# A change to a kernel

A Trainium2 kernel in Tile for eight cores. Each change is traced through the code before it is run; then its result is given, and at the end why.

## The inputs

From the reference program:

~~~python
D_MODEL = 1024
BATCH = 1
SEQ = 512
DEPTH = 2
N_MIXERS = 2
SSD_EXPAND = 2
D_INNER = SSD_EXPAND * D_MODEL
HEAD_DIM = 64
N_SSD_HEADS = D_INNER // HEAD_DIM
N_SSD_GROUPS = 4
HEADS_PER_GROUP = N_SSD_HEADS // N_SSD_GROUPS
D_STATE = 128
SSD_CONV = 4
CHUNK = 128
D_XBC = D_INNER + 2 * N_SSD_GROUPS * D_STATE
D_IN_PROJ = D_INNER + D_XBC + N_SSD_HEADS
DT_MIN = 1e-3
DT_MAX = 1e-1
A_MIN = 1.0
A_MAX = 16.0
POOL_WINDOWS = (2, 4, 8, 16)
N_POOL_GROUPS = len(POOL_WINDOWS)
POOL_GROUP_DIM = D_MODEL // N_POOL_GROUPS
D_FF = 2816
FFN_CONV = 3
EPS = 1e-6
kernel_name = 'hybrid_ssd_pool_convffn_trunk'
~~~

The reference program's inputs, by name, type and shape, before any split over the cores:

~~~text
x: bfloat16 [1, 512, 1024]
ssd_w_in: bfloat16 [1, 1024, 5152]
ssd_conv_w: bfloat16 [1, 4, 3072]
ssd_conv_b: bfloat16 [1, 3072]
ssd_dt_bias: bfloat16 [1, 32]
ssd_a_log: bfloat16 [1, 32]
ssd_d: bfloat16 [1, 32]
ssd_norm_w: bfloat16 [1, 2048]
ssd_w_out: bfloat16 [1, 2048, 1024]
pool_w: bfloat16 [1, 4, 256, 256]
pool_scale: bfloat16 [1, 1024]
ffn_w_up: bfloat16 [2, 1024, 5632]
ffn_conv_w: bfloat16 [2, 3, 5632]
ffn_conv_b: bfloat16 [2, 5632]
ffn_w_down: bfloat16 [2, 2816, 1024]
norm_mix_pre: bfloat16 [2, 1024]
norm_mix_post: bfloat16 [2, 1024]
norm_ffn_pre: bfloat16 [2, 1024]
norm_ffn_post: bfloat16 [2, 1024]
~~~

## The kernel

This version passes the check below. Parts that the changes do not touch are left out, as marked.

~~~python
import ml_dtypes
import numpy as np
import concourse.bass as bass
from concourse import mybir
BF = mybir.dt.bfloat16
F32 = mybir.dt.float32
ACT = mybir.ActivationFunctionType
OP = mybir.AluOpType
NH = 2
SEQ, D = 512, 1024
TH = SEQ // NH
TC = TH // 8
NCH = TH // 128
EPS = 1e-6
FB = [(0, 128), (128, 128), (256, 96)]
WINDOWS = (2, 4, 8, 16)
NP = 2
NB = 8 // NP
def input_shard_spec():
    return {
        "ssd_w_out": (None, ("core_a", "core_b", "hbm"), None),
        "ffn_w_down": (None, ("core_a", "core_b", "hbm"), None),
    }
# ... lines 24 to 43 left out
def kernel(tc, ins, outs):
# ... lines 45 to 60 left out
    G = [list(range(8))]
    n_sems = 64
    with tc.sbuf_pool(name="cst", bufs=1) as cp, \
# ... lines 64 to 66 left out
        def mm_tile():
            return mmp.tile([128, 512], F32, name="mm", tag="mm")
        def ms_tile():
            return msp.tile([128, 512], F32, name="ms", tag="ms")
        spid = nc.sync.partition_id()
        gpid = nc.gpsimd.partition_id()
        cb = cp.tile([128, 3, 128], BF, name="cb")
        nc.scalar.dma_start(out=cb[:], in_=c_bf[:, :, :])
        idf = cp.tile([128, 128], F32, name="idf")
        ident, mstrict, mtri = cb[:, 0, :], cb[:, 1, :], cb[:, 2, :]
        nc.scalar.preload_act_table_set("natural_log_exp_and_others")
        TO = NH * TC
        xown = cp.tile([TO, D], BF, name="xown")
        for h in range(NH):
            nc.sync.dma_start(out=xown[TC * h:TC * (h + 1), :], in_=x[0, bass.ds(spid * TC + h * TH, TC), :])
        prow = cp.tile([72, 128], BF, name="prow")
        names = ["norm_mix_pre", "norm_mix_post", "norm_ffn_pre", "norm_ffn_post"]
        nc.scalar.dma_start(out=prow[0:16, :], in_=ins["norm_mix_pre"][:, :].rearrange("l (b p) -> (l b) p", p=128))
        win = cp.tile([128, 8, 772], BF, name="win")
        wi = ins["ssd_w_in"]
        hv = cp.tile([128, 12], BF, name="hv")
        crow = cp.tile([5, 512], BF, name="crow")
        cw, cbi = ins["ssd_conv_w"], ins["ssd_conv_b"]
        def load_in(c0, start, n):
            nc.sync.dma_start(out=win[:, :, c0:c0 + n],
                              in_=wi[0, :, bass.ds(start, n)].rearrange("(k p) c -> p k c", p=128))
        def load_hv(eng, pid, i, nm):
            eng.dma_start(out=hv[:, 4 * i:4 * i + 4], in_=ins[nm][0, bass.ds(pid * 4, 4)].partition_broadcast(128))
        segs = lambda pid: ((0, pid * 256, 256), (256, (pid // 2) * 128 + 2048, 128), (384, (pid // 2) * 128 + 2560, 128))
        apid = nc.scalar.partition_id()
        for c0, st, n in segs(gpid):
            nc.gpsimd.dma_start(out=crow[0:4, c0:c0 + n], in_=cw[0, :, bass.ds(st, n)])
        for c0, st, n in segs(apid):
# ... lines 100 to 109 left out
        nrow = cp.tile([1, 256], BF, name="nrow")
# ... lines 111 to 115 left out
        frow = cp.tile([16, 352], BF, name="frow")
# ... lines 117 to 122 left out
        wout = cp.tile([128, 2, D], BF, name="wout")
        nc.sync.dma_start(out=wout[:], in_=ins["ssd_w_out"][0].rearrange("(k p) c -> p k c", p=128))
        wup, wdn = [], []
        wpool = cp.tile([128, 8, 256], BF, name="wpool")
        bown = cp.tile([TC, NH, 4, TC], BF, name="bown")
        bhalo = cp.tile([128, NH, 4, TC], BF, name="bhalo")
        bprev = cp.tile([128, NH, 4, TC], BF, name="bprev") if NH > 1 else None
        for l in range(2):
            wu = cp.tile([128, 8, 704], BF, name=f"wup{l}")
# ... lines 132 to 136 left out
            wd = cp.tile([128, 3, D], BF, name=f"wdn{l}")
# ... lines 138 to 142 left out
            if l == 0:
                nc.sync.dma_start(out=wpool[:], in_=ins["pool_w"][0].rearrange("g (k p) d -> p (g k) d", p=128))
                nc.sync.dma_start(out=bown[:], in_=c_own[bass.ds(spid, 1)].rearrange("o h p g t -> p (o h) (g t)"))
                nc.sync.dma_start(out=bhalo[:], in_=c_halo[bass.ds(spid, 1)].rearrange("o h p g t -> p (o h) (g t)"))
                if NH > 1:
                    nc.sync.dma_start(out=bprev[:], in_=c_prev[bass.ds(spid, 1)].rearrange("o h p g t -> p (o h) (g t)"))
        onesb = cp.tile([128, 128], BF, name="onesb")
        nc.vector.memset(onesb[:], 1.0)
        mhalf = cp.tile([64, 4], F32, name="mhalf")
        nc.vector.memset(mhalf[:], -0.5)
        onesf = cp.tile([64, 128], F32, name="onesf")
        nc.vector.memset(onesf[:], 1.0)
        pcol = cp.tile([128, 72], F32, name="pcol")
        ccol = cp.tile([128, 4, 5], F32, name="ccol")
        fcol = cp.tile([128, 3, 16], F32, name="fcol")
        W = {"mix_pre": 0, "mix_post": 16, "ffn_pre": 32, "ffn_post": 48, "pool_scale": 64}
        def bcT(ap, n):
            return ap.unsqueeze(2).to_broadcast([ap.shape[0], ap.shape[1], n])
        def wc(nm, l=0):
            o = W[nm] + 8 * l
            return pcol[:, o:o + 8]
        ps = ms_tile()
        pb = ps[:].bitcast(BF)
        nc.tensor.transpose(pb[:, 0:16], prow[0:16, :], ident[0:16, 0:16])
        nc.vector.tensor_copy(pcol[:, 0:16], pb[:, 0:16])
        mixw = pcol[:, 0:8]
        junk = wk.tile([TO, D], BF, name="junk", tag="junk", bufs=1)
        ss = cp.tile([TO, 1], F32, name="ss")
        nc.scalar.activation(junk[:], xown[:], ACT.Square, accum_out=ss[:])
        rs = cp.tile([TO, 1], F32, name="rs")
        nc.scalar.activation(rs[:], ss[:], ACT.Ln, bias=EPS, scale=1.0 / D)
        nc.scalar.activation(rs[:], rs[:], ACT.Exp, scale=-0.5)
        xn = wk.tile([TO, D], BF, name="xn", tag="junk2", bufs=1)
        nc.vector.tensor_scalar(xn[:], xown[:], rs[:, 0:1], None, OP.mult)
        ps = mm_tile()
        pb = ps[:].bitcast(BF)[:, 0:8 * TO].rearrange("p (b t) -> p b t", b=8)
        for b in range(8):
            nc.tensor.transpose(pb[:, b, :], xn[:, 128 * b:128 * (b + 1)], ident[0:TO, 0:TO])
        hown = cp.tile([128, NH, 8, TC], BF, name="hown")
        for h in range(NH):
            nc.vector.tensor_tensor(hown[:, h], pb[:, :, TC * h:TC * h + TC], bcT(mixw, TC), OP.mult)
        ps = mm_tile()
        pb = ps[:].bitcast(BF)[:, 0:8 * TO].rearrange("p (b t) -> p b t", b=8)
        for b in range(8):
            nc.tensor.transpose(pb[:, b, :], xown[:, 128 * b:128 * (b + 1)], ident[0:TO, 0:TO])
        xo = []
        for h in range(NH):
            xx = cp.tile([128, 8, TC], F32, name=f"xo{h}")
            nc.scalar.activation(xx[:], pb[:, :, TC * h:TC * h + TC], ACT.Copy)
            xo.append(xx)
        cdiag = cp.tile([128, 4, 5, 128], BF, name="cdiag")
        dcol = cp.tile([128, 2], F32, name="dcol")
        ddiag = cp.tile([128, 2, 128], BF, name="ddiag")
        fdiag = cp.tile([128, 2, 2, 3, 128], BF, name="fdiag")
        pcomb = cp.tile([128, 8], F32, name="pcomb")
        PE_BLK = [(0, 2), (1, 2)]
        def prep_conv():
            ps = ms_tile()
            pb = ps[:].bitcast(BF)
            for b in range(4):
                nc.tensor.transpose(pb[:, 6 * b:6 * b + 5], crow[0:5, 128 * b:128 * b + 128], ident[0:5, 0:5])
            nc.vector.tensor_copy(ccol[:], pb[:, 0:24].rearrange("p (b j) -> p b j", b=4)[:, :, 0:5])
            for b in range(4):
                for j in range(5):
                    nc.vector.tensor_scalar(cdiag[:, b, j, :], ident, ccol[:, b, j:j + 1], 0.5, OP.mult, OP.mult)
            hd = hv[:, 8:12].rearrange("p (b e) -> p b e", e=2)
            nc.vector.tensor_copy(dcol[0:64, :], hd[0:64, :, 0])
            nc.vector.tensor_copy(dcol[64:128, :], hd[64:128, :, 1])
            for b in range(2):
                nc.vector.tensor_scalar(ddiag[:, b, :], ident, dcol[:, b:b + 1], None, OP.mult)
        def ftap(b, i, l, j, n):
            o = 6 * i + 3 * l + j
            return fcol[0:n, b, o:o + 1]
        def fbias(b, i, l, n):
            o = 12 + 2 * i + l
            return fcol[0:n, b, o:o + 1]
        def prep_rest():
            ps = ms_tile()
            pb = ps[:].bitcast(BF)
            nc.tensor.transpose(pb[:, 0:72], prow[0:72, :], ident[0:72, 0:72])
            nc.vector.tensor_copy(pcol[:, 16:72], pb[:, 16:72])
            ncol = wk.tile([128, 2], F32, name="ncol", tag="ncol")
            for k in range(2):
                nc.tensor.transpose(pb[:, 256 + 2 * k:257 + 2 * k], nrow[0:1, 128 * k:128 * k + 128], ident[0:1, 0:1])
                nc.vector.tensor_copy(ncol[:, k:k + 1], pb[:, 256 + 2 * k:257 + 2 * k])
            for b, (f0, fn) in enumerate(FB):
                nc.tensor.transpose(pb[0:fn, 128 + 16 * b:144 + 16 * b], frow[:, f0:f0 + fn], ident[0:16, 0:16])
                nc.vector.tensor_copy(fcol[0:fn, b, :], pb[0:fn, 128 + 16 * b:144 + 16 * b])
            for l in range(2):
                for q, (i, b) in enumerate(PE_BLK):
                    n = FB[b][1]
                    for j in range(3):
                        nc.vector.tensor_scalar(fdiag[0:n, l, q, j, 0:n], ident[0:n, 0:n], ftap(b, i, l, j, n), None, OP.mult)
            for k in range(2):
                nc.vector.tensor_scalar(wout[:, k, :], wout[:, k, :], ncol[:, k:k + 1], 0.5, OP.mult, OP.mult)
            nc.vector.tensor_tensor(pcomb[:], wc("pool_scale"), wc("mix_post", 1), OP.mult)
        rsv, agv = {}, {}
        shared = []
        for h in range(NH):
            for p in range(NP):
                rt = cp.tile([128, 8, NB, TC], BF, name=f"rs_{h}{p}")
                at = cp.tile([128, 8, NB, TC], BF, name=f"ag_{h}{p}")
                for st in ("in", "mix", "f0", "f1"):
                    rsv[st, h, p] = rt
                    agv[st, h, p] = at
                shared += [rt[:], at[:]]
        ssr, hrv, fin = [], [], []
        for h in range(NH):
            a = cp.tile([TC, 8, 1], F32, name=f"ssr{h}")
            b_ = cp.tile([128, D], BF, name=f"hr{h}")
            c = nc.dram_tensor(f"fin{h}", [8 * TC, D], BF)
# ... lines 254 to 257 left out
        with tc.collective(replica_groups=G, shared_outs=shared, sems=n_sems) as cc:
            si = [0]
            def nsem():
                si[0] += 1
                return cc.sems[si[0] - 1]
            def send(dst, src, **kw):
                s = nsem()
                n = cc.remote_dma_broadcast_einops(dst, src, remote_sem=s, **kw)
                return (s, n, dst)
            def wait(hd_):
                s, n, dst = hd_
                cc.wait_inc(s, n, acquire=[dst])
            def P(d):
                return ("pe", d)
            def L(d):
                return ("lat", d)
            def stat(sq):
                p1 = ms_tile()
                for b in range(8):
                    nc.tensor.matmul(p1[0:TC, 0:1], sq[:, b, :], onesb[:, 0:1], start=b == 0, stop=b == 7)
                sb = wk.tile([TC, 1], F32, name="st_s", tag="st_s")
                nc.vector.tensor_scalar(sb[:], p1[0:TC, 0:1], 1.0 / D, EPS, OP.mult, OP.add)
                r = wk.tile([TC, 1], BF, name="st_r", tag="st_r")
                nc.gpsimd.tensor_tensor(r[:], sb[:], mhalf[0:TC, 0:1], OP.pow)
                yield L(1.3)
                p2 = ms_tile()
                nc.tensor.matmul(p2[:, 0:TC], r[:, 0:1].to_broadcast([TC, 128]), ident[0:TC, 0:TC], start=True, stop=True)
                return p2[:, 0:TC].unsqueeze(1)
            def postnorm(h, S, w, sq_src=None, out_bf=None):
                sq = wk.tile([128, 8, TC], BF, name="sq", tag="sq", bufs=3)
                nc.scalar.activation(sq[:], S if sq_src is None else sq_src, ACT.Square)
                mw = wk.tile([128, 8, TC], F32, name="mw", tag="mw", bufs=4)
                nc.vector.tensor_tensor(mw[:], S, bcT(w, TC), OP.mult)
                yield L(0.5)
                r = yield from stat(sq)
                nc.vector.tensor_tensor(mw[:], mw[:], r.to_broadcast([128, 8, TC]), OP.mult)
                dst = xo[h] if out_bf is None else out_bf
                nc.vector.tensor_tensor(dst[:], xo[h][:], mw[:], OP.add)
            def prenorm(h, w, out, pieces):
                sq = wk.tile([128, 8, TC], BF, name="sq2", tag="sq", bufs=3)
                nc.scalar.activation(sq[:], xo[h][:], ACT.Square)
                xw = wk.tile([128, 8, TC], F32, name="xw", tag="mw", bufs=4)
                nc.vector.tensor_tensor(xw[:], xo[h][:], bcT(w, TC), OP.mult)
                yield L(1.2)
                r = yield from stat(sq)
                n = 8 // pieces
                for p in range(pieces):
                    S_ = slice(n * p, n * p + n)
                    nc.vector.tensor_tensor(out[:, S_], xw[:, S_], r.to_broadcast([128, n, TC]), OP.mult)
            def rs_piece(st, h, p, src):
                return send(rsv[st, h, p][:], src[:], rearrange="R p S f g -> S p R f g")
            def evac(b, dst, ps):
                sv = ps[:, 0:TH].rearrange("p (s t) -> p s t", s=8)
                if b % 2 == 0:
                    nc.scalar.activation(dst, sv, ACT.Copy)
                else:
                    nc.vector.tensor_copy(dst, sv)
            def rs_send(st, h, lhs, rhs, early):
                K = len(rhs)
                hs = []
                for p in range(NP):
                    src = wk.tile([128, 8, NB, TC], BF, name="rssrc", tag="rssrc", bufs=4)
                    pss = []
                    e = early if p == 0 else 0
                    if e:
                        for b in range(NB):
                            ps = mm_tile()
                            pss.append(ps)
                            for k in range(e):
                                nc.tensor.matmul(ps[:, 0:TH], lhs(k, NB * p + b), rhs[k], start=k == 0, stop=False)
                        yield P(0.131 * e * NB)
                    for b in range(NB):
                        ps = pss[b] if e else mm_tile()
                        for k in range(e, K):
                            nc.tensor.matmul(ps[:, 0:TH], lhs(k, NB * p + b), rhs[k], start=k == 0, stop=k == K - 1)
                        evac(b, src[:, :, b, :], ps)
                        yield P(0.131 * (K - e))
                    hs.append(rs_piece(st, h, p, src))
                return hs
            def rs_recv(st, h, hs, scale=None):
                yield L(1.6)
                acc = mm_tile()[:, 0:8 * TC].rearrange("p (b t) -> p b t", b=8)
                for p in range(NP):
                    rt = rsv[st, h, p]
                    wait(hs[p])
                    src = rt
                    if scale is not None:
                        src = wk.tile([128, 8, NB, TC], BF, name="rsc", tag="rsc")
                        nc.vector.tensor_tensor(src[:], rt[:], scale.unsqueeze(2).to_broadcast([128, 8, NB, TC]), OP.mult)
                        yield L(0.7)
                    for r in range(8):
                        nc.tensor.matmul(acc[:, NB * p:NB * (p + 1), :], ident, src[:, r], start=r == 0, stop=r == 7)
                    yield P(0.55)
                return acc
            def ag_send(st, h, hb):
                return [send(agv[st, h, p][:], hb[:, NB * p:NB * (p + 1), :], repeat="R p f g -> S p R f g")
                        for p in range(NP)]
            def ag_wait(st, h, hs):
                for p in range(NP):
                    wait(hs[p])
                return [agv[st, h, k // NB][:, :, k % NB, :] for k in range(8)]
            pre = {}
            carry = cp.tile([128, 256], F32, name="carry")
            carryb = cp.tile([128, 256], BF, name="carryb")
            def halo_init(tile_, prev_tile, n, hl):
                if prev_tile is None:
                    nc.vector.memset(tile_[0:n, 0:hl], 0.0)
                else:
                    nc.vector.tensor_copy(tile_[0:n, 0:hl], prev_tile[0:n, TH:TH + hl])
            dtx = cp.tile([128, 4, 4], F32, name="dtx")
            dta = cp.tile([128, 4, 4], F32, name="dta")
            dt = cp.tile([128, 4, 4], F32, name="dt")
            aexp = cp.tile([128, 4], F32, name="aexp")
            adt = cp.tile([128, 4, 4], BF, name="adt")
            def dtproj(h):
                n = NCH
                S_ = slice(h * n, (h + 1) * n)
                pt = ms_tile()
                for k in range(8):
                    nc.tensor.matmul(pt[0:4, 0:TH], win[:, k, 768:772], agv["in", h, k // NB][:, :, k % NB, :],
                                     start=k == 0, stop=k == 7)
                dtt = wk.tile([4, TH], F32, name="dtt", tag="dtt")
                nc.vector.tensor_copy(dtt[:], pt[0:4, 0:TH])
                ps = ms_tile()
                for t in range(n):
                    nc.tensor.transpose(ps[:, 4 * t:4 * t + 4], dtt[:, 128 * t:128 * t + 128], idf[0:4, 0:4])
                nc.vector.tensor_tensor(dtx[:, S_], ps[:, 0:4 * n].rearrange("p (c h) -> p c h", c=n),
                                        hv[:, 0:4].unsqueeze(1).to_broadcast([128, n, 4]), OP.add)
                nc.scalar.activation(dta[:, S_], dtx[:, S_], ACT.Abs)
                nc.scalar.activation(dta[:, S_], dta[:, S_], ACT.Exp, scale=-1.0)
                nc.scalar.activation(dta[:, S_], dta[:, S_], ACT.Ln, bias=1.0)
                nc.vector.scalar_tensor_tensor(dt[:, S_], dtx[:, S_], 0.0, dta[:, S_], OP.max, OP.add)
                nc.vector.scalar_tensor_tensor(adt[:, S_], dt[:, S_], -1.0, aexp[:].unsqueeze(1).to_broadcast([128, n, 4]),
                                               OP.mult, OP.mult)
            def inproj(h, rhs, hook=None):
                zs = wk.tile([128, 2, TH], BF, name="zs", tag="zs", bufs=NH)
                cv = wk.tile([128, 4, TH], BF, name="cv", tag="cv", bufs=NH)
                def conv(b):
                    pt = pre[b, h]
                    ps2 = mm_tile()
                    for j in range(4):
                        nc.tensor.matmul(ps2[:, 0:TH], cdiag[:, b, j, :], pt[:, j:j + TH], start=j == 0, stop=False)
                    nc.tensor.matmul(ps2[:, 0:TH], cdiag[:, b, 4, :], onesb[:, 0:1].to_broadcast([128, TH]), start=False, stop=True)
                    th = wk.tile([128, TH], BF, name="th", tag="th")
                    nc.scalar.activation(th[:], ps2[:, 0:TH], ACT.Tanh)
                    nc.vector.scalar_tensor_tensor(cv[:, b, :], th[:], 1.0, ps2[:, 0:TH], OP.add, OP.mult)
                for b in range(6):
                    ps = mm_tile()
                    c0 = 256 + 128 * b if b < 4 else 128 * (b - 4)
                    for k in range(8):
                        nc.tensor.matmul(ps[:, 0:TH], win[:, k, c0:c0 + 128], rhs[k], start=k == 0, stop=k == 7)
                    if b < 4:
                        pt = cp.tile([128, TH + 3], BF, name=f"pre{b}_{h}")
                        halo_init(pt, pre.get((b, h - 1)), 128, 3)
                        pre[b, h] = pt
                        nc.scalar.activation(pt[:, 3:3 + TH], ps[:, 0:TH], ACT.Copy)
                    else:
                        th = wk.tile([128, TH], BF, name="thz", tag="th")
                        nc.scalar.activation(th[:], ps[:, 0:TH], ACT.Tanh, scale=0.5)
                        nc.vector.scalar_tensor_tensor(zs[:, b - 4, :], th[:], 1.0, ps[:, 0:TH], OP.add, OP.mult)
                    yield P(1.05)
                    if b == 1 and hook is not None:
                        hook()
                    if 2 <= b < 5:
                        conv(b - 2)
                        yield P(0.65)
                    if b == 4:
                        conv(3)
                        yield P(0.65)
                return zs, cv
            def ssd(h, zs, cv):
                yg = wk.tile([128, 2, TH], BF, name="yg", tag="yg", bufs=NH)
                st = {}
                def s1(c):
                    gc = h * NCH + c
                    L_ = slice(128 * c, 128 * (c + 1))
                    bank = ms_tile()
                    tp = bank[:, 0:192].bitcast(BF)
                    q = bank[:, 256:512]
                    lm = wk.tile([128, 4, 128], BF, name="lm", tag="lm")
                    nc.vector.tensor_tensor(lm[:], mstrict.unsqueeze(1).to_broadcast([128, 4, 128]),
                                            adt[:, gc, :].unsqueeze(2).to_broadcast([128, 4, 128]), OP.mult)
                    for b in range(3):
                        nc.tensor.transpose(tp[:, 128 * b:128 * b + 128], cv[:, b, L_], ident)
                    nc.tensor.matmul(q[:, 0:128], cv[:, 2, L_], cv[:, 3, L_], start=True, stop=True)
                    nc.tensor.matmul(q[:, 128:132], mstrict, adt[:, gc, :], start=True, stop=True)
                    nc.tensor.matmul(q[:, 132:136], onesb[:], adt[:, gc, :], start=True, stop=True)
                    dps = mm_tile()
                    for j in range(4):
                        nc.tensor.matmul(dps[:, 128 * j:128 * j + 128], lm[:, j, :], mtri, start=True, stop=True)
                    sm = wk.tile([128, 8], F32, name="sm", tag="sm")
                    nc.scalar.activation(sm[:], q[:, 128:136], ACT.Exp)
                    le = wk.tile([128, 4, 128], BF, name="le", tag="le")
                    nc.scalar.activation(le[:].rearrange("p h l -> p (h l)"), dps[:], ACT.Exp)
                    xdt = wk.tile([128, 256], BF, name="xdt", tag="xdt")
                    dtb = dt[:, gc, :].unsqueeze(2).to_broadcast([128, 4, 64])
                    nc.vector.tensor_tensor(xdt[:].rearrange("p (h q) -> p h q", h=4),
                                            tp[:, 0:256].rearrange("p (h q) -> p h q", h=4), dtb, OP.mult)
                    cbm = wk.tile([128, 128], BF, name="cbm", tag="cbm")
                    nc.vector.tensor_tensor(cbm[:], q[:, 0:128], mtri, OP.mult)
                    bn = None
                    if gc < 3:
                        bn = wk.tile([128, 128], BF, name="bn", tag="bn")
                        nc.scalar.activation(bn[:], tp[:, 256:384], ACT.Copy)
                    st[c] = [sm, le, xdt, cbm, bn]
                def s2(c):
                    gc = h * NCH + c
                    L_ = slice(128 * c, 128 * (c + 1))
                    sm, le, xdt, cbm, bn = st[c]
                    cs = None
                    if gc > 0:
                        aps = mm_tile()
                        for j in range(4):
                            nc.tensor.matmul(aps[:, 128 * j:128 * j + 128],
                                             adt[:, gc, j:j + 1].to_broadcast([128, 128]), mtri, start=True, stop=True)
                        ea = wk.tile([128, 4, 128], BF, name="ea", tag="ea")
                        nc.scalar.activation(ea[:].rearrange("p h l -> p (h l)"), aps[:], ACT.Exp)
                    xe = None
                    if gc < 3:
                        xe = wk.tile([128, 256], BF, name="xe", tag="xe")
                        nc.vector.tensor_tensor(xe[:].rearrange("p (h q) -> p h q", h=4),
                                                xdt[:].rearrange("p (h q) -> p h q", h=4),
                                                sm[:, 0:4].unsqueeze(2).to_broadcast([128, 4, 64]), OP.mult)
                    M = wk.tile([128, 4, 128], BF, name="M", tag="M")
                    nc.vector.tensor_tensor(M[:], le[:], cbm[:].unsqueeze(1).to_broadcast([128, 4, 128]), OP.mult)
                    if gc > 0:
                        cs = wk.tile([128, 4, 128], BF, name="cs", tag="cs")
                        nc.vector.tensor_tensor(cs[:], ea[:], cv[:, 3, L_].unsqueeze(1).to_broadcast([128, 4, 128]), OP.mult)
                    st[c] += [M, cs, xe]
                def s3(c):
                    gc = h * NCH + c
                    L_ = slice(128 * c, 128 * (c + 1))
                    sm, le, xdt, cbm, bn, M, cs, xe = st[c]
                    first, last = gc == 0, gc == 3
                    yp = mm_tile()
                    for b in range(2):
                        o = yp[:, 256 * b:256 * b + 256]
                        nc.tensor.matmul(o, ddiag[:, b, :], cv[:, b, L_].unsqueeze(1).to_broadcast([128, 2, 128]),
                                         start=True, stop=False)
                        if not first:
                            nc.tensor.matmul(o, carryb[:, 128 * b:128 * b + 128], cs[:, 2 * b:2 * b + 2, :], start=False, stop=False)
                        nc.tensor.matmul(o, xdt[:, 128 * b:128 * b + 128], M[:, 2 * b:2 * b + 2, :], start=False, stop=True)
                    if not last:
                        stp = mm_tile()
                        nc.tensor.matmul(stp[:, 0:256], bn[:], xe[:], start=True, stop=True)
                        if first:
                            nc.vector.tensor_copy(carry[:], stp[:, 0:256])
                        else:
                            c3 = carry[:].rearrange("p (h q) -> p h q", h=4)
                            nc.vector.tensor_tensor(c3, c3, sm[:, 4:8].unsqueeze(2).to_broadcast([128, 4, 64]), OP.mult)
                            nc.vector.tensor_tensor(carry[:], carry[:], stp[:, 0:256], OP.add)
                        nc.scalar.activation(carryb[:], carry[:], ACT.Copy)
                    yv = yp[:].rearrange("p (b e l) -> p b e l", b=2, e=2)
                    for e in range(2):
                        P_ = slice(64 * e, 64 * e + 64)
                        nc.vector.tensor_tensor(yg[P_, :, L_], yv[P_, :, e, :], zs[P_, :, L_], OP.mult)
                    sq = wk.tile([128, 2, 128], BF, name="ysq", tag="ysq")
                    nc.scalar.activation(sq[:], yg[:, :, L_], ACT.Square)
                    st[c].append(sq)
                for c in range(NCH):
                    s1(c)
# ... lines 519 to 528 left out
                yield L(0.6)
                p1 = ms_tile()
                for s_ in range(8):
                    c, o = divmod(TC * s_, 128)
                    sq = st[c][-1]
                    for b in range(2):
                        nc.tensor.matmul(p1[0:TC, s_:s_ + 1], sq[:, b, o:o + TC], onesb[:, 0:1], start=b == 0, stop=b == 1)
                ssn = wk.tile([TC, 8], F32, name="ssn", tag="ssn")
                nc.vector.tensor_copy(ssn[:], p1[0:TC, 0:8])
# ... lines 538 to 540 left out
            def mix_scale(h, hss):
                wait(hss)
                s8 = ssr[h][:].rearrange("p s f -> p (s f)").rearrange("p (g e) -> p g e", e=2)
                s4 = wk.tile([TC, 4], F32, name="s4", tag="s4")
                nc.vector.tensor_tensor(s4[:], s8[:, :, 0], s8[:, :, 1], OP.add)
                nc.vector.tensor_scalar(s4[:], s4[:], 0.25 / 512, EPS, OP.mult, OP.add)
                r4 = wk.tile([TC, 4], F32, name="r4", tag="r4")
                nc.gpsimd.tensor_tensor(r4[:], s4[:], mhalf[0:TC, :], OP.pow)
                yield L(1.3)
                dg = wk.tile([TC, 4, TC], BF, name="dg4", tag="dg4")
                nc.vector.tensor_tensor(dg[:], ident[0:TC, 0:TC].unsqueeze(1).to_broadcast([TC, 4, TC]),
                                        r4[:].unsqueeze(2).to_broadcast([TC, 4, TC]), OP.mult)
                yield L(0.4)
                p2 = ms_tile()
                nc.tensor.matmul(p2[:, 0:4 * TC], onesb[0:TC, :], dg[:].rearrange("p g t -> p (g t)"), start=True, stop=True)
                rb = wk.tile([128, 4, 2, TC], BF, name="rb", tag="rb")
                nc.vector.tensor_copy(rb[:], p2[:, 0:4 * TC].rearrange("p (g t) -> p g t", g=4).unsqueeze(2).to_broadcast([128, 4, 2, TC]))
                return rb[:].rearrange("p g e t -> p (g e) t")
            fpre = {}
            def ffn_up(l, h, rhs):
                hid = wk.tile([128, 3, TH], BF, name="hid", tag="hid", bufs=NH)
                sgs = {}
                def mms(b, i, ps, k0, k1):
                    f0, n = FB[b]
                    for k in range(k0, k1):
                        nc.tensor.matmul(ps[0:n, 0:TH], wup[l][:, k, 352 * i + f0:352 * i + f0 + n], rhs[k],
                                         start=k == 0, stop=k == 7)
                def post(b, i, ps):
                    f0, n = FB[b]
                    pt = wk.tile([128, TH + 2], BF, name="fpre", tag=f"fpre{b}{i}", bufs=NH)
                    halo_init(pt, fpre.get((l, b, i, h - 1)), n, 2)
                    fpre[l, b, i, h] = pt
                    nc.scalar.activation(pt[0:n, 2:2 + TH], ps[0:n, 0:TH], ACT.Copy)
                    if (i, b) in PE_BLK:
                        return
                    v = wk.tile([128, TH], F32, name="vacc", tag="vacc")
                    nc.vector.tensor_scalar(v[0:n, :], pt[0:n, 0:TH], ftap(b, i, l, 0, n), fbias(b, i, l, n), OP.mult, OP.add)
                    nc.vector.scalar_tensor_tensor(v[0:n, :], pt[0:n, 1:1 + TH], ftap(b, i, l, 1, n), v[0:n, :], OP.mult, OP.add)
                    vb = wk.tile([128, TH], BF, name="vb", tag="vb", bufs=5)
                    nc.vector.scalar_tensor_tensor(vb[0:n, :], pt[0:n, 2:2 + TH], ftap(b, i, l, 2, n), v[0:n, :], OP.mult, OP.add)
                    sgs[b, i] = vb
                def gate(b):
                    n = FB[b][1]
                    sg = wk.tile([128, TH], BF, name="sg", tag="sg", bufs=4)
                    nc.scalar.activation(sg[0:n, :], sgs[b, 0][0:n, :], ACT.Silu)
                    sgs[b, 0] = sg
                def mul(b):
                    n = FB[b][1]
                    nc.vector.tensor_tensor(hid[0:n, b, :], sgs[b, 1][0:n, :], sgs[b, 0][0:n, :], OP.mult)
                def pconv(b, i):
                    n = FB[b][1]
                    pt = fpre[l, b, i, h]
                    q = PE_BLK.index((i, b))
                    ps2 = mm_tile()
                    for j in range(3):
                        nc.tensor.matmul(ps2[0:n, 0:TH], fdiag[0:n, l, q, j, 0:n], pt[0:n, j:j + TH], start=j == 0, stop=j == 2)
                    if i == 0:
                        sg = wk.tile([128, TH], BF, name="sg", tag="sg", bufs=4)
                        nc.scalar.activation(sg[0:n, :], ps2[0:n, 0:TH], ACT.Silu, bias=fbias(b, i, l, n))
                        sgs[b, 0] = sg
                    else:
                        nc.vector.scalar_tensor_tensor(hid[0:n, b, :], ps2[0:n, 0:TH], fbias(b, i, l, n), sgs[b, 0][0:n, :],
                                                       OP.add, OP.mult)
                g, v = mm_tile(), mm_tile()
                for p in range(NP):
                    mms(0, 0, g, NB * p, NB * p + NB)
# ... lines 607 to 611 left out
                for b in (1, 2):
                    for i in range(2):
                        ps = mm_tile()
                        mms(b, i, ps, 0, 8)
                        post(b, i, ps)
# ... lines 617 to 619 left out
                        elif b == 1:
                            pass
                        if b == 2 and i == 1:
                            pconv(2, 0)
                        yield P(1.05)
                return hid, lambda: pconv(2, 1)
            def ffn_down(l, h, hid, tail):
                lhs = lambda k, b: wdn[l][0:FB[k][1], k, 128 * b:128 * b + 128]
                rhs = [hid[0:FB[k][1], k, :] for k in range(3)]
                K = 3
                hs = []
                st = f"f{l}"
                for p in range(NP):
                    src = wk.tile([128, 8, NB, TC], BF, name="rssrc", tag="rssrc", bufs=4)
# ... lines 634 to 642 left out
                    for b in range(NB):
                        k0 = 2 if b in pss else 0
                        ps = pss[b] if b in pss else mm_tile()
                        for k in range(k0, K):
                            nc.tensor.matmul(ps[:, 0:TH], lhs(k, NB * p + b), rhs[k], start=k == 0, stop=k == K - 1)
                        evac(b, src[:, :, b, :], ps)
                        yield P(0.131 * (K - k0))
                    hs.append(rs_piece(st, h, p, src))
                return hs
            def pool_mix(h):
                u = wk.tile([128, 8, TC], BF, name="ub", tag="hb", bufs=4)
                yield from prenorm(h, wc("mix_pre", 1), u, 1)
                yield L(0.4)
                tp = ms_tile()[0:TC, :].bitcast(BF)
                for b in range(8):
                    nc.tensor.transpose(tp[:, 128 * b:128 * b + 128], u[:, b, :], ident)
                un = wk.tile([TC, D], BF, name="un", tag="un")
# ... lines 660 to 663 left out
                yield L(2.4)
                mx = mm_tile()[:, 0:8 * TC].rearrange("p (b t) -> p b t", b=8)
                for b in range(8):
                    C = slice(128 * b, 128 * b + 128)
                    nc.tensor.matmul(mx[:, b, :], un[:, C], bown[:, h, b // 2, :], start=True, stop=False)
                    if h > 0:
                        nc.tensor.matmul(mx[:, b, :], hrv[h - 1][:, C], bprev[:, h, b // 2, :], start=False, stop=False)
                    nc.tensor.matmul(mx[:, b, :], hrv[h][:, C], bhalo[:, h, b // 2, :], start=False, stop=True)
                mb = wk.tile([128, 8, TC], BF, name="mb", tag="mb")
                nc.scalar.activation(mb[:], mx, ACT.Copy)
                yield P(0.6)
                yield L(0.5)
                S = mm_tile()[:, 0:8 * TC].rearrange("p (b t) -> p b t", b=8)
# ... lines 677 to 681 left out
                ms = wk.tile([128, 8, TC], F32, name="msc", tag="msc", bufs=1)
                nc.vector.tensor_tensor(ms[:], S, bcT(wc("pool_scale"), TC), OP.mult)
                yield P(0.5)
                yield from postnorm(h, S, pcomb[:], sq_src=ms[:])
            def finish_half(h, S):
                xb = wk.tile([128, 8, TC], BF, name="xb", tag="hb", bufs=4)
                yield from postnorm(h, S, wc("ffn_post", 1), out_bf=xb)
                yield L(0.8)
                tp = ms_tile()[0:TC, :].bitcast(BF)
                for b in range(8):
                    nc.tensor.transpose(tp[:, 128 * b:128 * b + 128], xb[:, b, :], ident)
                on = wk.tile([TC, D], BF, name="on", tag="un")
                nc.vector.tensor_copy(on[:, 0:512], tp[:, 0:512])
                nc.scalar.activation(on[:, 512:1024], tp[:, 512:1024], ACT.Copy)
                hd_ = send(fin[h][:, :], on[:], repeat="R p f -> S (R p) f")
                wait(hd_)
                nc.sync.dma_start(out=out[0, h * TH:(h + 1) * TH, :], in_=fin[h][:, :])
            def stream(h, rhs):
                if h == 0:
                    def hook():
                        dtproj(1)
                        nc.scalar.preload_act_table_set("exp_and_others")
                    dtproj(0)
                    zs, cv = yield from inproj(0, rhs, hook)
                    prep_rest()
                else:
                    yield L(6.0)
                    zs, cv = yield from inproj(1, rhs)
                yg, hss = yield from ssd(h, zs, cv)
                hs = yield from rs_send("mix", h, lambda k, b: wout[:, k, 128 * b:128 * b + 128],
                                        [yg[:, 0, :], yg[:, 1, :]], 0)
                sc = yield from mix_scale(h, hss)
                S = yield from rs_recv("mix", h, hs, scale=sc)
                yield from postnorm(h, S, wc("mix_post", 0))
                for l in range(2):
                    hb = wk.tile([128, 8, TC], BF, name="hb", tag="hb", bufs=4)
                    yield from prenorm(h, wc("ffn_pre", l), hb, NP)
                    hs = ag_send(f"f{l}", h, hb)
                    rhs = ag_wait(f"f{l}", h, hs)
                    yield L(1.9)
                    hid, tail = yield from ffn_up(l, h, rhs)
                    hs = yield from ffn_down(l, h, hid, tail)
                    S = yield from rs_recv(f"f{l}", h, hs)
                    if l == 0:
                        yield from postnorm(h, S, wc("ffn_post", 0))
                        yield from pool_mix(h)
                    else:
                        yield from finish_half(h, S)
            E = mybir.EngineType
            with tc.manual_schedule(engines={E.PE, E.Activation, E.DVE, E.Pool}):
                hs = [ag_send("in", h, hown[:, h]) for h in range(NH)]
                nc.scalar.activation(aexp[:], hv[:, 4:8], ACT.Exp)
                prep_conv()
                rin = [ag_wait("in", h, hs[h]) for h in range(NH)]
                gens = [stream(h, rin[h]) for h in range(NH)]
                clock = [0.0] * NH
                pe = 0.0
                live = list(range(NH))
                while live:
                    h = min(live, key=lambda q: (clock[q], q))
                    try:
                        kind, d = next(gens[h])
                    except StopIteration:
                        live.remove(h)
                        continue
                    if kind == "pe":
                        pe = max(pe, clock[h]) + d
                        clock[h] = pe
                    else:
                        clock[h] += d
~~~

## The check

Each version is built for the chip and then run in the instruction-level simulator with its race detector on. The run must end, and the outputs must be finite and agree with the reference within bounds. A version can fail by a data race, a semaphore race, a deadlock, NaN or inf, wrong values, a read of memory that it has not written, or a refusal by the build. The simulator fills memory that was never written with NaN and refuses most reads of bytes that still belong to an earlier tile. Tile gives a tile its slot at its first write; tiles of one tag take their slots in the order in which the code first writes them, while other ready work may be reordered; a deadlock over slots is found when the kernel is built.

## Change 1, to the kernel above

~~~diff
--- before.py
+++ after.py
@@ -195,6 +195,7 @@
         ddiag = cp.tile([128, 2, 128], BF, name="ddiag")
         fdiag = cp.tile([128, 2, 2, 3, 128], BF, name="fdiag")
         pcomb = cp.tile([128, 8], F32, name="pcomb")
+        ncol_ = cp.tile([128, 2], F32, name="ncol")
         PE_BLK = [(0, 2), (1, 2)]
         def prep_conv():
             ps = ms_tile()
@@ -221,7 +222,7 @@
             pb = ps[:].bitcast(BF)
             nc.tensor.transpose(pb[:, 0:72], prow[0:72, :], ident[0:72, 0:72])
             nc.vector.tensor_copy(pcol[:, 16:72], pb[:, 16:72])
-            ncol = wk.tile([128, 2], F32, name="ncol", tag="ncol")
+            ncol = ncol_
             for k in range(2):
                 nc.tensor.transpose(pb[:, 256 + 2 * k:257 + 2 * k], nrow[0:1, 128 * k:128 * k + 128], ident[0:1, 0:1])
                 nc.vector.tensor_copy(ncol[:, k:k + 1], pb[:, 256 + 2 * k:257 + 2 * k])
@@ -233,9 +234,10 @@
                     n = FB[b][1]
                     for j in range(3):
                         nc.vector.tensor_scalar(fdiag[0:n, l, q, j, 0:n], ident[0:n, 0:n], ftap(b, i, l, j, n), None, OP.mult)
+            nc.vector.tensor_tensor(pcomb[:], wc("pool_scale"), wc("mix_post", 1), OP.mult)
+        def prep_wout():
             for k in range(2):
-                nc.vector.tensor_scalar(wout[:, k, :], wout[:, k, :], ncol[:, k:k + 1], 0.5, OP.mult, OP.mult)
-            nc.vector.tensor_tensor(pcomb[:], wc("pool_scale"), wc("mix_post", 1), OP.mult)
+                nc.vector.tensor_scalar(wout[:, k, :], wout[:, k, :], ncol_[:, k:k + 1], 0.5, OP.mult, OP.mult)
         rsv, agv = {}, {}
         shared = []
         for h in range(NH):
@@ -389,7 +391,7 @@
                 nc.vector.scalar_tensor_tensor(dt[:, S_], dtx[:, S_], 0.0, dta[:, S_], OP.max, OP.add)
                 nc.vector.scalar_tensor_tensor(adt[:, S_], dt[:, S_], -1.0, aexp[:].unsqueeze(1).to_broadcast([128, n, 4]),
                                                OP.mult, OP.mult)
-            def inproj(h, rhs, hook=None):
+            def inproj(h, rhs, hooks):
                 zs = wk.tile([128, 2, TH], BF, name="zs", tag="zs", bufs=NH)
                 cv = wk.tile([128, 4, TH], BF, name="cv", tag="cv", bufs=NH)
                 def conv(b):
@@ -416,8 +418,8 @@
                         nc.scalar.activation(th[:], ps[:, 0:TH], ACT.Tanh, scale=0.5)
                         nc.vector.scalar_tensor_tensor(zs[:, b - 4, :], th[:], 1.0, ps[:, 0:TH], OP.add, OP.mult)
                     yield P(1.05)
-                    if b == 1 and hook is not None:
-                        hook()
+                    if b in hooks:
+                        hooks[b]()
                     if 2 <= b < 5:
                         conv(b - 2)
                         yield P(0.65)
@@ -425,6 +427,30 @@
                         conv(3)
                         yield P(0.65)
                 return zs, cv
+            dec = {}
+            def decay(gc):
+                lm = wk.tile([128, 4, 128], BF, name="lm", tag="lm")
+                nc.vector.tensor_tensor(lm[:], mstrict.unsqueeze(1).to_broadcast([128, 4, 128]),
+                                        adt[:, gc, :].unsqueeze(2).to_broadcast([128, 4, 128]), OP.mult)
+                q = ms_tile()
+                nc.tensor.matmul(q[:, 0:4], mstrict, adt[:, gc, :], start=True, stop=True)
+                nc.tensor.matmul(q[:, 4:8], onesb[:], adt[:, gc, :], start=True, stop=True)
+                sm = wk.tile([128, 8], F32, name="sm", tag="sm", bufs=4)
+                nc.scalar.activation(sm[:], q[:, 0:8], ACT.Exp)
+                ea = None
+                if gc > 0:
+                    aps = mm_tile()
+                    for j in range(4):
+                        nc.tensor.matmul(aps[:, 128 * j:128 * j + 128],
+                                         adt[:, gc, j:j + 1].to_broadcast([128, 128]), mtri, start=True, stop=True)
+                    ea = wk.tile([128, 4, 128], BF, name="ea", tag="ea", bufs=3)
+                    nc.scalar.activation(ea[:].rearrange("p h l -> p (h l)"), aps[:], ACT.Exp)
+                dps = mm_tile()
+                for j in range(4):
+                    nc.tensor.matmul(dps[:, 128 * j:128 * j + 128], lm[:, j, :], mtri, start=True, stop=True)
+                le = wk.tile([128, 4, 128], BF, name="le", tag="le", bufs=4)
+                nc.scalar.activation(le[:].rearrange("p h l -> p (h l)"), dps[:], ACT.Exp)
+                dec[gc] = (sm, le, ea)
             def ssd(h, zs, cv):
                 yg = wk.tile([128, 2, TH], BF, name="yg", tag="yg", bufs=NH)
                 st = {}
@@ -434,21 +460,10 @@
                     bank = ms_tile()
                     tp = bank[:, 0:192].bitcast(BF)
                     q = bank[:, 256:512]
-                    lm = wk.tile([128, 4, 128], BF, name="lm", tag="lm")
-                    nc.vector.tensor_tensor(lm[:], mstrict.unsqueeze(1).to_broadcast([128, 4, 128]),
-                                            adt[:, gc, :].unsqueeze(2).to_broadcast([128, 4, 128]), OP.mult)
                     for b in range(3):
                         nc.tensor.transpose(tp[:, 128 * b:128 * b + 128], cv[:, b, L_], ident)
                     nc.tensor.matmul(q[:, 0:128], cv[:, 2, L_], cv[:, 3, L_], start=True, stop=True)
-                    nc.tensor.matmul(q[:, 128:132], mstrict, adt[:, gc, :], start=True, stop=True)
-                    nc.tensor.matmul(q[:, 132:136], onesb[:], adt[:, gc, :], start=True, stop=True)
-                    dps = mm_tile()
-                    for j in range(4):
-                        nc.tensor.matmul(dps[:, 128 * j:128 * j + 128], lm[:, j, :], mtri, start=True, stop=True)
-                    sm = wk.tile([128, 8], F32, name="sm", tag="sm")
-                    nc.scalar.activation(sm[:], q[:, 128:136], ACT.Exp)
-                    le = wk.tile([128, 4, 128], BF, name="le", tag="le")
-                    nc.scalar.activation(le[:].rearrange("p h l -> p (h l)"), dps[:], ACT.Exp)
+                    sm, le, ea = dec[gc]
                     xdt = wk.tile([128, 256], BF, name="xdt", tag="xdt")
                     dtb = dt[:, gc, :].unsqueeze(2).to_broadcast([128, 4, 64])
                     nc.vector.tensor_tensor(xdt[:].rearrange("p (h q) -> p h q", h=4),
@@ -459,19 +474,12 @@
                     if gc < 3:
                         bn = wk.tile([128, 128], BF, name="bn", tag="bn")
                         nc.scalar.activation(bn[:], tp[:, 256:384], ACT.Copy)
-                    st[c] = [sm, le, xdt, cbm, bn]
+                    st[c] = [sm, le, xdt, cbm, bn, ea]
                 def s2(c):
                     gc = h * NCH + c
                     L_ = slice(128 * c, 128 * (c + 1))
-                    sm, le, xdt, cbm, bn = st[c]
+                    sm, le, xdt, cbm, bn, ea = st[c]
                     cs = None
-                    if gc > 0:
-                        aps = mm_tile()
-                        for j in range(4):
-                            nc.tensor.matmul(aps[:, 128 * j:128 * j + 128],
-                                             adt[:, gc, j:j + 1].to_broadcast([128, 128]), mtri, start=True, stop=True)
-                        ea = wk.tile([128, 4, 128], BF, name="ea", tag="ea")
-                        nc.scalar.activation(ea[:].rearrange("p h l -> p (h l)"), aps[:], ACT.Exp)
                     xe = None
                     if gc < 3:
                         xe = wk.tile([128, 256], BF, name="xe", tag="xe")
@@ -487,7 +495,7 @@
                 def s3(c):
                     gc = h * NCH + c
                     L_ = slice(128 * c, 128 * (c + 1))
-                    sm, le, xdt, cbm, bn, M, cs, xe = st[c]
+                    sm, le, xdt, cbm, bn, ea, M, cs, xe = st[c]
                     first, last = gc == 0, gc == 3
                     yp = mm_tile()
                     for b in range(2):
@@ -567,7 +575,7 @@
                                          start=k == 0, stop=k == 7)
                 def post(b, i, ps):
                     f0, n = FB[b]
-                    pt = wk.tile([128, TH + 2], BF, name="fpre", tag=f"fpre{b}{i}", bufs=NH)
+                    pt = wk.tile([128, TH + 2], BF, name="fpre", tag=f"fpre{b}{i}", bufs=NH + 1)
                     halo_init(pt, fpre.get((l, b, i, h - 1)), n, 2)
                     fpre[l, b, i, h] = pt
                     nc.scalar.activation(pt[0:n, 2:2 + TH], ps[0:n, 0:TH], ACT.Copy)
@@ -698,15 +706,15 @@
                 nc.sync.dma_start(out=out[0, h * TH:(h + 1) * TH, :], in_=fin[h][:, :])
             def stream(h, rhs):
                 if h == 0:
-                    def hook():
+                    def h1():
                         dtproj(1)
                         nc.scalar.preload_act_table_set("exp_and_others")
+                        prep_rest()
                     dtproj(0)
-                    zs, cv = yield from inproj(0, rhs, hook)
-                    prep_rest()
+                    zs, cv = yield from inproj(0, rhs, {1: h1, 2: lambda: decay(0), 3: lambda: decay(1), 4: prep_wout})
                 else:
                     yield L(6.0)
-                    zs, cv = yield from inproj(1, rhs)
+                    zs, cv = yield from inproj(1, rhs, {1: lambda: decay(2), 3: lambda: decay(3)})
                 yg, hss = yield from ssd(h, zs, cv)
                 hs = yield from rs_send("mix", h, lambda k, b: wout[:, k, 128 * b:128 * b + 128],
                                         [yg[:, 0, :], yg[:, 1, :]], 0)
@@ -738,7 +746,8 @@
                 pe = 0.0
                 live = list(range(NH))
                 while live:
-                    h = min(live, key=lambda q: (clock[q], q))
+                    t = max(pe, min(clock[q] for q in live))
+                    h = min(q for q in live if clock[q] <= t)
                     try:
                         kind, d = next(gens[h])
                     except StopIteration:
~~~

### Trace

1. The diff, in order.
- `ncol_ = cp.tile([128, 2], F32, name="ncol")` replaces the `wk` tile of tag `ncol`.
- `prep_rest` keeps `pcol`, `ncol`, `fcol`, `fdiag` and `pcomb`; the in-place scaling of `wout` becomes `prep_wout`.
- `inproj` takes a dict `hooks`, run after the yield of block b.
- `decay(gc)` is new: tags `lm`, `sm` (bufs=4), `ea` (bufs=3), `le` (bufs=4); one ms tile and one or two mm tiles.
- `s1` and `s2` lose those operations, and `s1`, `s2`, `s3` carry `ea` in `st[c]`.
- `fpre{b}{i}` goes from NH to NH+1 slots.
- `stream` passes hooks; `prep_rest` moves into `h1` at b=1.
- The picker becomes `t = max(pe, ...)`, then the lowest h with `clock[q] <= t`.

2. `ncol_`: is it written before it is read? `prep_rest` does `ncol = ncol_` and `nc.vector.tensor_copy(ncol[:, k:k + 1], ...)` for k=0,1. It runs in `h1`, b=1 of stream 0. `prep_wout` reads both columns at b=4 of the same stream, on the same engine, with Tile tracking the dependency. The only other tile named `ncol` was in `wk` and is gone.

3. `wout`: its scaling must precede its matmul use. The readers are the `rs_send("mix", ...)` lambdas, issued after `ssd`, hence after all six blocks of stream 0's `inproj`. Stream 1 reads it later still, if stream 0 leads (step 8). `prep_wout` is called once, so each k is scaled once by `ncol * 0.5`, with the same arithmetic as before. The write occurs before the matmul in the trace, so Tile records a read-after-write edge.

4. `prep_rest` earlier: are its sources loaded? `prow`, `nrow` and `frow` get DMAs above; some of those lines are left out, but all lie before the collective block, and the move stays inside that block. `pcol[:, 16:72]` is written before `pcomb` reads columns 64:72 and 24:32. `fdiag` reads `fcol` after its writes. Its ms tile is allocated and consumed inside one call, with no yield.

5. Decay inputs, by hand. `aexp` is written before the streams start. `dtproj(0)` writes `adt[:, 0:2]` before `inproj(0)`. decay(0) runs after b=2's yield, decay(1) after b=3's. `dtproj(1)`, in `h1`, writes `adt[:, 2:4]`. decay(2) and decay(3) run in stream 1 at b=1 and b=3. If stream 1 comes after `h1`, every `adt` read follows its write. Each `dec[gc]` is set before `s1` looks it up, because `ssd(h)` follows the whole of `inproj(h)`.

   Shapes: `q[:, 0:4]` and `q[:, 4:8]` are both written, then `q[:, 0:8]` gives `sm`; users take 0:4 and 4:8 as before. The second `start=True` in this bank clears has_written bits but, as the Trainium skill's PSUM page says, not the data; the first group is already finished. `aps` and `dps` have four completed 128-column groups each. All matmul operands are BF in SBUF, outputs are F32 in PSUM, and the Exps run on ScalarE.

6. Slots. `sm` and `le` have one tile per gc, 0 to 3, in four slots, so no tile is ever recycled. `ea` has gc 1, 2, 3 in three slots. `lm` is read by `dps` matmuls in the same call, so its release never depends on a later stage. Does the order inside `decay` block itself? DVE writes `lm`; PE does q, aps, dps; ACT does sm, ea, le. The in-order queues meet the tiles in the same order, and `lm`, `q`, `aps` and `dps` are read inside the same call, so no circle forms inside `decay`. An mm tile held across a yield, such as `acc` in `rs_recv`, only reduces the free slots; `decay` empties each of its tiles with operations issued at once. Bufs of the PSUM pools are in left-out lines, but no decay PSUM tile stays open at a yield.

7. Unpacking. `s1` stores six items, `s2` unpacks six and appends `[M, cs, xe]`, and `s3` unpacks nine: `sm, le, xdt, cbm, bn, ea, M, cs, xe`. Then `sq` is last, and `st[c][-1]` finds it. For gc=0, `ea` is None and `if gc > 0` skips `cs`; `not first` skips its matmul. For gc=3, `bn` and `xe` are None and `if not last` skips them. In `s1`, `q[:, 128:136]` is no longer written, and nothing printed reads it.

8. The picker: can stream 1 overtake? That would leave `pre.get((b, 0))` None, giving a zero halo, or `adt` unwritten. First trip: clocks 0, 0, pe=0, t=0, h=0. It yields P(1.05), so pe=clock[0]=1.05; t=1.05 and min picks 0 again although clock[1]=0. Every P yield leaves clock[0]=pe<=t, so all of `inproj(0)` (6×1.05+4×0.65=8.9) runs before stream 1's first step. At stream 0's first L beyond that, stream 1 runs, yields L(6.0), clock[1]=6<=t, and starts `inproj(1)`. Thus `dtproj(1)`, `prep_rest`, `prep_wout` and `pre[b,0]` all exist.

   Middle trip: stream 0 in L(0.6) has clock about pe+0.6; stream 1 issues one P(1.05), pe rises past it, and h=0 is picked next. Stream 1 therefore gains at most gaps, with its own 8.9 of projection still to do, so the `carry` chain (gc 0, 1 then 2, 3), `fpre` and `hrv[0]` keep h=0 ahead. `ssd` is partly left out, so its exact yields are unseen. Last trip: after stream 0 leaves `live`, only q=1 remains, and t >= clock[1], so min is never empty.

9. `fpre` when stream 0 leads: the order can be l0h0, l1h0, l0h1, l1h1. The tile l0h0 is held until l0h1's `halo_init`; l1h0 until l1h1's. At l0h1 three are live, which is three slots. l1h1 then takes l0h0's slot, released by an earlier operation. Two slots would have closed a circle there; NH+1 opens it. `hid`, with two slots, is held by at most one layer per stream, since its readers are in the same stream's `ffn_down`. `vb` and `sg` also stay open over yields, with some uses in left-out lines of `ffn_up`; the lead of stream 0 means its PE steps run unbroken, so stream 0 can interrupt stream 1 but is not alternated with it block by block.

10. Remote buffers. `agv["in", 1]` is reused by f0. Could another core overwrite it while `dtproj(1)` still reads? A peer sends f0 for h=1 only after `rs_recv("mix", 1)`, which needs this core's mix send; that depends on `yg`, hence on `le` or `ea`, hence on `adt` and the PE read. Moving `adt`'s use into `decay` keeps that chain. The semaphore count per send is unaltered, and all cores trace the same order.

11. Space: `sm`, `le`, `ea` and six `fpre` tags (516 bytes each) add some 6 KiB at most; weights and buffers printed leave ample room in 208 KiB.

12. Weighing: no certain fault was found. The riskiest new access is `adt[:, gc, :]` in decay(2), issued from stream 1 while its writer sits in stream 0; `h = min(q for q in live if clock[q] <= t)`, with stream 0's all-P projection, closes it. The remaining doubt is slot pressure among partly hidden lines in `ffn_up`. The forecast is a pass.

Verdict before the run: it passes the check (chance of passing: 83 in 100).

### Result

The version passed the check.

## Why change 1 passed

A near version deadlocked:

~~~text
concourse.bass_interp.DeadlockException: Deadlock detected!
Tile fpre_1620 (needed by I-1621, InstTensorCopy from kernel.py::368) is waiting for a slot of tag 'fpre21' of pool 'wk' (bufs=2); all of that tag's slots are held by fpre_1051, fpre_1553.
If the tiles on a line above must be live at the same time, raise bufs= for their tag or give some of them another tag.
Core 0, ins I-1628, InstActivation from kernel.py::607 deadlocked waiting for instruction I-1622, InstActivation from kernel.py::581 to start in instruction I-1628
Core 0, ins I-1634, InstMatmult from kernel.py::604 deadlocked waiting for instruction I-1621, InstTensorCopy from kernel.py::368 to complete in instruction I-1634
[cut]
~~~

From that version to this one:

~~~diff
--- before.py
+++ after.py
@@ -576,5 +576,5 @@
                 def post(b, i, ps):
                     f0, n = FB[b]
-                    pt = wk.tile([128, TH + 2], BF, name="fpre", tag=f"fpre{b}{i}", bufs=NH)
+                    pt = wk.tile([128, TH + 2], BF, name="fpre", tag=f"fpre{b}{i}", bufs=NH + 1)
                     halo_init(pt, fpre.get((l, b, i, h - 1)), n, 2)
                     fpre[l, b, i, h] = pt
~~~

The place most likely to break is the `fpre` ring in `post`. A tile of stream 0 is read in two places: by its own convolution, and later by stream 1's `halo_init`, which copies `prev_tile[0:n, TH:TH + hl]`. Its slot therefore stays held until stream 1 reaches the same layer.

The new picker takes the lowest stream with `clock[q] <= t`, so stream 0 can run ahead and write layer 1's tile before stream 1 writes layer 0's. Layer 0 and layer 1 of stream 0 are then both live when stream 1 needs a third tile. `bufs=NH + 1` gives three slots. The fourth tile finds layer 0's first slot free, because its last reader came earlier.

The near version had `bufs=NH`. Its message says `fpre_1620`, needed by the tensor copy I-1621, waits while `fpre_1051` and `fpre_1553` hold both slots of `fpre21`. A tensor copy there means a halo with a previous tile, so stream 1. The holders are likely stream 0's layers 0 and 1. I-1621 is itself a reader that must free the first, so nothing moves.

The rule, that a slot stays held until the tile's readers are done, is how Tile releases a slot; the message names the holders, and the code shows their readers. The earlier kernel had two slots too; its picker, always the lowest clock, likely kept stream 1 from falling a layer behind.

On a chip. No chip run of this version is shown, and a pass in the simulator leaves that open.

The trace in hindsight. The forecast was right, and step 9 decided it: it set out the order l0h0, l1h0, l0h1, l1h1, counted three live tiles at l0h1 and said that two slots would close a circle. The near version's message agrees. Recounted: 6×1.05+4×0.65 is 8.9; a `fpre` tile is 258×2 = 516 bytes; six items plus three make the nine that `s3` unpacks.

Step 11's "some 6 KiB at most" rests on the default slot count of `wk`, which is left out. Steps 8 and 9 lean on yields in `ssd` and `ffn_up` that are partly unseen. Step 12 ranked `adt` in decay(2) as riskiest, whereas the near run failed on `fpre`. The pass settles the slot doubt in `ffn_up`.

To carry over. When a change lets one of two interleaved streams run ahead, count the live tiles of each tag that the other stream still reads as a halo, in the new order of first writes, and compare that count with `bufs`.
